# A change to a kernel

A Trainium2 kernel in raw Bass. Each change is traced through the code before it is run; then its result is given, and at the end why.

## The inputs

From the reference program:

~~~python
D_MODEL = 1024
BATCH = 1
SEQ = 512
DEPTH = 1
DEC_BATCH = 8
DEC_SEQ = 8
PAST_LEN = 1024
PAGE_SIZE = 128
N_META = 16
HEAD_DIM = 64
N_HEADS = D_MODEL // 128
N_KV = N_HEADS // 4
Q_PER_KV = N_HEADS // N_KV
WINDOW = 128
ATT_BLOCK = 128
GLA_HEADS = 4
GLA_DK = D_MODEL // 2
GLA_DV = D_MODEL
GLA_HK = GLA_DK // GLA_HEADS
GLA_HV = GLA_DV // GLA_HEADS
GLA_RANK = 16
GLA_TAU = 16.0
GLA_CHUNK = 64
N_GROUPS = 4
EXP_PER_GROUP = 8
N_EXPERTS = N_GROUPS * EXP_PER_GROUP
TOP_K = 2
D_EXPERT = D_MODEL // 4
DN_ALPHA = (2.0 * DEPTH) ** 0.25
DN_BETA = (8.0 * DEPTH) ** -0.25
EPS = 1e-5
IN_WIDTHS = (N_HEADS * HEAD_DIM, N_KV * HEAD_DIM, N_KV * HEAD_DIM, GLA_DK, GLA_DK, GLA_DV, GLA_RANK, GLA_DV, 2 * D_MODEL)
kernel_name = "hybrid_swa_gla_hmoe_decoder_step"
~~~

The reference program's inputs, by name, type and shape:

~~~text
x_prompt: float32 [1, 512, 1024]
x_sample: float32 [8, 8, 1024]
state_swa_k: float32 [1, 8, 128, 2, 64]
state_swa_v: float32 [1, 8, 128, 2, 64]
state_gla: float32 [1, 8, 4, 128, 256]
meta_tokens: float32 [16, 1024]
ln_emb_g: float32 [1024]
ln_emb_b: float32 [1024]
w_in: float32 [1, 1024, 5904]
b_gate: float32 [1, 2048]
attn_sink: float32 [1, 8]
w_alpha2: float32 [1, 16, 512]
b_alpha: float32 [1, 512]
gla_norm_g: float32 [1, 1024]
w_attn_br: float32 [1, 512, 1024]
w_gla_br: float32 [1, 1024, 1024]
w_out: float32 [1, 1024, 1024]
ln1_g: float32 [1, 1024]
ln1_b: float32 [1, 1024]
w_router_group: float32 [1, 1024, 4]
b_router_group: float32 [1, 4]
w_router_expert: float32 [1, 1024, 32]
b_router_expert: float32 [1, 32]
w_exp_gate: float32 [1, 32, 1024, 256]
w_exp_up: float32 [1, 32, 1024, 256]
w_exp_down: float32 [1, 32, 256, 1024]
ln2_g: float32 [1, 1024]
ln2_b: float32 [1, 1024]
~~~

## The kernel

This version passes the check below. Parts that the changes do not touch are left out, as marked.

~~~python
import concourse.bass as bass
from concourse import mybir
from contextlib import ExitStack
P = 128
D = 1024
KC = D // P
SEQ, NB_S, T_S, N_META = 512, 8, 8, 16
NS = NB_S * T_S
TQ = SEQ + NS
T = TQ + N_META
TILES = 5
ROWS = [P, P, P, P, NS]
ROWS_ALL = [P, P, P, P, NS + N_META]
HQ = TQ // 2
HA = T // 2
HEADS, N_KV, HD, WINDOW = 8, 2, 64, 128
GH, HK, HV = 4, 128, 256
CH = 64
NCH = SEQ // CH
RANK = 16
# ... lines 21 to 23 left out
C_Q, C_K, C_V, C_GQ, C_GK, C_GV, C_GA, C_GR, C_GATE = 0, 512, 640, 768, 1280, 1792, 2816, 2832, 3856
# ... lines 25 to 40 left out
    _at += _w
VEC_W = _at
UNITS = [("p", j, pair) for j in range(4) for pair in range(4)] + [("s", bg, kv) for bg in range(2) for kv in range(2)]
def job_order():
# ... lines 45 to 55 stand in the diff
    o += [(("ktok", 0), "V"), (("ktok", 1), "V")]
    o += [(("kbT", x), "A") for x in range(2)]
    n = len(UNITS)
    for u in range(n + 3):
        if u < n:
            o.append((("s", u), "V"))
        if 0 <= u - 2 < n:
            o.append((("pT", u - 2), "A"))
        if 0 <= u - 3 < n:
            o.append((("o", u - 3), "V"))
# ... lines 66 to 75 stand in the diff
            o += [((n, m, x), eng) for m in (2 * y, 2 * y + 1) for x in range(2)]
    for i in range(TILES + 1):
        if i < TILES:
            o += [(("mix", x, i), "V") for x in range(2)]
        if i:
            o += [(("h1T", i - 1, 0), "A"), (("h1T", i - 1, 1), "A"), (("rt", i - 1), "V")]
# ... lines 82 to 90 stand in the diff
    at = {}
    top = 0
    for n, w in (("const", CONST_W), ("vec", VEC_W), ("lng", D), ("lnb", D), ("wrt", KC * 36), ("small", 256),
                 ("ring", (RING + 2) * SLOT), ("hT", KC * T), ("gq", GH * TQ), ("gk", GH * T), ("gv", TILES * D),
                 ("yaT", 4 * TQ), ("osb", TILES * D), ("R", 11200)):
# ... lines 96 to 104 left out
    gla_end = inside("R", [("kem", 2 * 5 * P), ("am", 2 * 5 * 64), ("Sp", 9 * 256), ("s0", 8 * 256), ("kes", 8 * P),
# ... lines 106 to 109 left out
    e1 = inside("R", [("qT", 4 * SEQ), ("qs", 4 * NS), ("kT", T), ("v", TILES * P), ("vm", P), ("vn", 8 * P), ("ktok", 2 * P), ("X", 0)])
    assert inside("X", [("dx", 2 * T), ("dt", 2 * T), ("den", 2 * T)]) <= top
    assert inside("X", [("S", 3 * 512), ("PT", 3 * 512), ("sbk", 8 * P), ("sbv", 8 * P), ("kbT", 8 * P), ("stat", 3 * 16)]) <= top
    assert inside("R", [("sgA", 4 * HQ), ("sgB", 4 * HQ)]) <= top
# ... lines 114 to 123 left out
def decoder_kernel(nc, A, O):
# ... lines 125 to 129 left out
    DRAINS = {}
# ... lines 131 to 139 left out
    with ctx:
        arena_base = -(-nc.sbuf_base // 32) * 32
        ctx.enter_context(nc.sbuf_tensor("arena", [P, AT["end"] // 4], f32))
# ... lines 143 to 156 left out
        def sem(name):
            return ctx.enter_context(nc.semaphore(name))
# ... lines 159 to 174 left out
        lo_r, lo_ln = rounded("hlo_r", [P, 5, T]), rounded("hlo_ln", [P, 3, T])
        gq, gk = sb("gq", [P, GH, TQ]), sb("gk", [P, GH, T])
        sg = sb("gq", [P, 8, TQ])
        gv, ygT = sb("gv", [P, TILES, D]), sb("gv", [P, 8, TQ])
        h, osb, mixT = sb("gv", [P, TILES, D]), sb("osb", [P, TILES, D]), sb("osb", [P, 8, TQ])
# ... lines 180 to 182 left out
        qT, kT, v, vm = sb("qT", [P, 4, SEQ]), sb("kT", [P, T]), sb("v", [P, TILES, P]), sb("vm", [P, P])
        vn, ktok = sb("vn", [P, 8, P]), sb("ktok", [P, 2, P])
        gaT = sb("gaT", [P, T])
        dx, dt_, den = sb("dx", [P, 2, T]), sb("dt", [P, 2, T]), sb("den", [P, 2, T])
        S, PT = sb("S", [P, 3, 512]), sb("PT", [P, 3, 4 * P])
# ... lines 188 to 190 left out
        Sp, s0, kes = sb("Sp", [P, 9, 256]), sb("s0", [P, 8, 256]), sb("kes", [P, 8, P])
# ... lines 192 to 194 left out
        fin, em = small[:, 0:68].rearrange("p (g c) -> p g c", c=17), small[:, 68:104].rearrange("p (g c) -> p g c", c=9)
# ... lines 196 to 205 left out
        w2 = ctx.enter_context(nc.sbuf_tensor("w2", [RANK, GH * HK], f32))
# ... lines 207 to 226 left out
        def bank(key):
            return psum[INDEX[key] % NBANK]
# ... lines 229 to 232 left out
        w2_in = sem("w2_in")
# ... lines 234 to 246 left out
        tables_in = sem("tables_in")
        ln_in = sem("ln_in")
        wchunk = [sem(f"wchunk{n}") for n in range(RING)]
        psum_full = sem("psum_full")
        act_drained = sem("act_drained")
        dve_drained = sem("dve_drained")
# ... lines 253 to 255 left out
        ln_std = sem("ln_std")
        h_hi = sem("h_hi")
        h_split = sem("h_split")
# ... lines 259 to 264 stand in the diff
        log_ready = sem("log_ready")
        dec_ready = sem("dec_ready")
        exp_ready = sem("exp_ready")
# ... lines 268 to 280 left out
        sp_final = sem("sp_final")
        s0_final = sem("s0_final")
# ... lines 283 to 314 left out
        def wait_job(eng, key):
            eng.wait_ge(act_drained if DRAINER[key] == "A" else dve_drained, DRAINS[key])
        def wait_full(eng, key):
            eng.wait_ge(psum_full, INDEX[key] + 1)
        def chunk_parts(n):
            slot = ring[:, CHUNKS.index(n) % RING, :]
            w_in = A["w_in"][0].rearrange("(k p) n -> p k n", p=P)
            place = slot.rearrange("p (k n) -> p k n", n=256)
            y = int(n[-1]) if n[-1].isdigit() else 0
            x = 256 * y
            if n[0] == "q":
                return place, [(place, A["w_q"].rearrange("(k p) n -> p k n", p=P)[:, :, x:x + 256])]
# ... lines 327 to 334 stand in the diff
                return place, [(place, A["w_gla_br"][0].rearrange("(k p) n -> p k n", p=P)[:, :, x:x + 256])]
            wa = A["w_attn_br"][0].rearrange("(v t p) n -> v p t n", v=2, p=HD)
            return place[:, 0:4, :], [(place[HD * kv:HD * kv + HD, 0:4, :], wa[kv][:, :, x:x + 256]) for kv in range(2)]
        def chunk(n):
            return chunk_parts(n)[0]
        def flat(n):
            w, c = KC * (RANK if n == "ga" else 256), CHUNKS.index(n) % RING
            return ring[:, c, 0:w], ring_r[:, c, 0:w], ring_r[:, RING + SPLIT.index(n) % 2, 0:w]
        def parts(n):
            w = RANK if n == "ga" else 256
            _, low, high = flat(n)
            return [ap.rearrange("p (k n) -> p k n", n=w) for ap in (high, low)]
        def wait_split(eng, n):
            eng.wait_ge(w_split, SPLIT.index(n) + 1)
        wo = [sb("gq", [P, KC, 512]), ring[:, RING:RING + 2, :].rearrange("p s (k n) -> p (s k) n", n=512)]
        def wait_chunk(eng, n):
            c = CHUNKS.index(n)
            total = sum(len(chunk_parts(m)[1]) for k, m in enumerate(CHUNKS[:c + 1]) if k % RING == c % RING)
            eng.wait_ge(wchunk[c % RING], 16 * total)
        @block.sync
        def _(sp):
            def wo_half_in(x):
# ... lines 357 to 363 stand in the diff
                for place, src in chunk_parts(n)[1]:
                    sp.dma_start(place, src).then_inc(wchunk[c % RING], 16)
                if n == "gatesA1":
                    wait_job(sp, ("yT", 4, 1))
# ... lines 368 to 370 left out
            def gate_up_in(e, s):
                for half, w in enumerate(("w_exp_gate", "w_exp_up")):
# ... lines 373 to 418 left out
        def _(pool):
            pool.memset(tb[:, :, :], PAD_ROW).then_inc(pad_ready, 1)
            pool.wait_ge(x_in, 16 * 6)
            pool.dma_start(w2[:, :], A["w_alpha2"][0]).then_inc(w2_in, 16)
# ... lines 423 to 450 left out
            pool.wait_ge(qk_ready, GH)
# ... lines 452 to 460 left out
            for g in range(GH):
                if g:
                    pool.wait_ge(s0_out, 16 * g)
# ... lines 464 to 470 stand in the diff
            pool.dma_start(lnb, A["ln1_b"][0].partition_broadcast(P)).then_inc(ln_in, 16)
            wait_job(pool, ("bB", 7, 1))
            for i in range(TILES):
# ... lines 474 to 545 left out
            pool.wait_ge(sp_out, 16 * GH)
            pool.wait_ge(s0_out, 16 * GH)
        @block.scalar
        def _(act):
            chain = [0]
            def link(ins):
                chain[0] += 1
                ins.then_inc(act_chain, 1)
                act.wait_ge(act_chain, chain[0])
# ... lines 555 to 563 left out
            act.dma_start(const[:, 384:CONST_W], A["const"][:, 384:CONST_W]).then_inc(tables_in, 16)
            def drain(key, out, in_, **kw):
                func = kw.pop("func", ACT.Copy)
                wait_full(act, key)
                act.activation(out, in_, func, **kw).then_inc(act_drained, 1)
# ... lines 569 to 574 left out
            for i in range(TILES):
                r = ROWS_ALL[i]
                wait_full(act, ("hT", i, 0))
                for k in range(4):
                    ins = act.activation(hx[:, k, i * P:i * P + r], bank(("hT", i, 0))[:, k * P:k * P + r], ACT.Identity,
# ... lines 580 to 583 left out
            def high(n):
                k = SPLIT.index(n)
                wait_chunk(act, n)
                if k >= 2:
# ... lines 588 to 608 stand in the diff
                act.activation(em[:, g, 0:8], dt_[:, b, 31:512:64], ACT.Exp, scale=1 / 16.0)
                link(act.activation(em[:, g, 8:9], dt_[:, b, TQ + 7:TQ + 8], ACT.Exp, scale=1 / 16.0))
                act.activation(den[:, b, :], dx[:, b, :], ACT.Exp, scale=-1 / 16.0)
                act.activation(dt_[:, b, :], dx[:, b, :], ACT.Exp, scale=1 / 16.0).then_inc(exp_ready, 1)
            def logs(g):
                b = g % 2
                if g >= 2:
                    act.wait_ge(qk_ready, g - 1)
                for x in range(2):
                    key = ("la", g, x)
                    wait_full(act, key)
                    act.activation(dx[:, b, x * HA:x * HA + HA], bank(key)[:, 0:HA], ACT.Identity,
                                   bias=vc("balpha")[:, g:g + 1]).then_inc(act_drained, 1)
                act.wait_ge(act_drained, DRAINS[("la", g, 1)])
# ... lines 623 to 641 stand in the diff
            n = len(UNITS)
            for u in range(n + 2):
                if u < n:
                    kind, a, b = UNITS[u]
                    st = stat[:, u % 3, :]
                    act.wait_ge(max_ready, u + 1)
                    if kind == "p":
                        lo = 0 if a else WINDOW - N_META
                        for kv in range(2):
                            pv = S[:, u % 3, kv * 256 + lo:kv * 256 + 256]
                            act.activation(pv, pv, ACT.Exp, bias=st[:, 2 + kv:3 + kv], accum_out=st[:, 6 + kv:7 + kv])
# ... lines 653 to 658 left out
                if 0 <= w < n:
# ... lines 660 to 662 left out
                    bk = bank(key)[:, :].rearrange("p (a c) -> p a c", a=4)
# ... lines 664 to 671 left out
                        act.activation(pt[:, 0], bk[:, 0], ACT.Copy).then_inc(act_drained, 1)
            wait_job(act, ("o", 19))
            act.wait_ge(out_done, 16 * 6)
            act.wait_ge(spilled, 16 * TILES)
# ... lines 676 to 687 stand in the diff
                    drain(key, osb[0:r, i, g * HV:g * HV + HV], bank(key)[0:r, 0:HV])
                    act.wait_ge(act_drained, DRAINS[key])
                    ins = act.activation(junk[0:r, :], osb[0:r, i, g * HV:g * HV + HV], ACT.Square,
                                         accum_out=ss[0:r, 4 * i + g:4 * i + g + 1])
# ... lines 692 to 702 stand in the diff
                for name, dst, o in (("gA", sgA, 0), ("gB", sgB, 8)):
                    for n in range(4):
                        m, x = 2 * y + n // 2, n % 2
                        if y:
                            wait_job(act, ("bB", m - 2, x))
                        drain((name, m, x), dst[:, n, :], bank((name, m, x))[:, 0:HQ], func=ACT.Sigmoid,
                              bias=vc("bgate")[:, o + m:o + m + 1])
                if y < 3:
                    high(f"gatesA{y + 1}")
                    high(f"gatesB{y + 1}")
            for i in range(TILES + 1):
                if i < TILES:
                    std(1, i)
                if i:
                    r = ROWS[i - 1]
                    for x in range(2):
                        drain(("h1T", i - 1, x), h1T[:, 4 * x:4 * x + 4, (i - 1) * P:(i - 1) * P + r],
                              bank(("h1T", i - 1, x))[:, :].rearrange("p (k c) -> p k c", k=4)[:, :, 0:r])
# ... lines 721 to 729 left out
            def silu(g, s):
                act.wait_ge(gu_full, g + 1)
                act.activation(sil[:, s, :], psum[2 + s][:, 0:F], ACT.Silu).then_inc(silu_done, 1)
# ... lines 733 to 767 left out
        def _(dve):
            chain = [0]
            def link(ins):
                chain[0] += 1
                ins.then_inc(dve_chain, 1)
                dve.wait_ge(dve_chain, chain[0])
# ... lines 774 to 783 left out
            def drain(key, out, in_):
                wait_full(dve, key)
                dve.tensor_copy(out, in_).then_inc(dve_drained, 1)
# ... lines 787 to 789 left out
            for i in range(TILES):
                statistics(h, i, ROWS_ALL[i])
                if i:
                    normalise(0, h, i - 1, ROWS_ALL[i - 1]).then_inc(xn_ready, 1)
            normalise(0, h, TILES - 1, ROWS_ALL[TILES - 1]).then_inc(xn_ready, 1)
            dve.wait_ge(const_in, 16 * 2)
            for i in range(TILES):
                r = ROWS_ALL[i]
                wait_full(dve, ("hT", i, 1))
                cols = slice(i * P, i * P + r)
                for k in range(4):
                    ins = dve.tensor_scalar(hx[:, 4 + k, cols], bank(("hT", i, 1))[:, k * P:k * P + r],
                                            vc("embg")[:, 4 + k:5 + k], vc("embb")[:, 4 + k:5 + k], ALU.mult, ALU.add)
                ins.then_inc(dve_drained, 1)
                wait_job(dve, ("hT", i, 1))
                link(dve.tensor_copy(hT_hi[:, 4:8, cols], hx[:, 4:8, cols]))
                dve.wait_ge(h_hi, i + 1)
                dve.tensor_tensor(hT_lo[:, :, cols], hx[:, :, cols], hT_hi[:, :, cols], ALU.subtract).then_inc(h_split, 1)
            def low(n):
# ... lines 809 to 824 stand in the diff
                link(dve.scalar_tensor_tensor(dx[:, b, :], dx[:, b, :], 0.0, dt_[:, b, :], ALU.min, ALU.subtract))
                link(dve.tensor_tensor_scan(dt_[:, b, :], cst("scan"), dx[:, b, :], 0.0, ALU.mult, ALU.add))
                bp = dt_[:, b, 0:SEQ].rearrange("p (c t) -> p c t", t=CH)
                dve.tensor_tensor(dx[:, b, 0:SEQ].rearrange("p (c t) -> p c t", t=CH), bp,
                                  bp[:, :, 31:32].broadcast_to([P, NCH, CH]), ALU.subtract)
                dve.tensor_tensor(dx[:, b, TQ:T], dt_[:, b, TQ:T], dt_[:, b, TQ + 7:TQ + 8].broadcast_to([P, N_META]),
# ... lines 831 to 833 left out
            def apply_decay(g):
                b = g % 2
                dve.wait_ge(exp_ready, g + 1)
                dve.tensor_copy(fin[:, g, 0:8], dt_[:, b, 63:512:64])
                dve.tensor_copy(fin[:, g, 8:16], dt_[:, b, 519:576:8])
                dve.tensor_copy(fin[:, g, 16:17], dt_[:, b, T - 1:T])
                dve.tensor_copy(gq[:, g, :], dt_[:, b, 0:TQ])
                dve.tensor_copy(gk[:, g, :], den[:, b, :]).then_inc(qk_ready, 1)
            decay(0)
# ... lines 843 to 851 stand in the diff
                    for x in range(2):
                        key = (n, g, x)
                        wait_full(dve, key)
                        c = dst[:, g, x * w:x * w + w]
                        dve.scalar_tensor_tensor(c, bank(key)[:, 0:w], HK ** -0.5 if n == "gq" else 1.0, c, ALU.mult,
                                                 ALU.mult).then_inc(dve_drained, 1)
                    if g % 2:
                        low({("gq", 1): "gk0", ("gq", 3): "gk1", ("gk", 1): "gv0", ("gk", 3): "gv1"}[(n, g)])
            dve.wait_ge(spilled, 16 * TILES)
            for x in range(4):
                for i in range(TILES):
                    r = ROWS_ALL[i]
                    drain(("gv", x, i), gv[0:r, i, 256 * x:256 * x + 256], bank(("gv", x, i))[0:r, 0:256])
                low(("gv2", "gv3", "gr0", "gr1")[x])
            drain(("ktok", 0), ktok[:, 0, :], bank(("ktok", 0))[:, 0:P])
            drain(("ktok", 1), ktok[0:NS, 1, :], bank(("ktok", 1))[0:NS, 0:P])
            n = len(UNITS)
            for u in range(n + 3):
                if u < n:
# ... lines 871 to 874 left out
                    if kind == "p":
                        lo = 0 if a else WINDOW - N_META
                        sv = S[:, u % 3, :].rearrange("p (k c) -> p k c", k=2)[:, :, lo:256]
                        dve.tensor_tensor(sv, bank(key)[:, :].rearrange("p (k c) -> p k c", k=2)[:, :, lo:256],
                                          bias[:, b, :, lo:256], ALU.add).then_inc(dve_drained, 1)
                        m, sink = 2, vc("sink")[:, 2 * b:2 * b + 2]
                    else:
                        sv = S[:, u % 3, 0:136].rearrange("p (k c) -> p k c", k=1)
                        dve.tensor_tensor(sv[:, 0, :], bank(key)[:, 0:136], sbias[:, b, :], ALU.add)\
                           .then_inc(dve_drained, 1)
                        m, sink = 1, vc("ssink")[:, b:b + 1]
                    dve.wait_ge(dve_drained, DRAINS[key])
# ... lines 887 to 891 left out
                if 0 <= w < n:
# ... lines 893 to 898 left out
                    if kind == "p":
                        lo = 0 if a else WINDOW - N_META
                        sv = S[:, w % 3, :].rearrange("p (k c) -> p k c", k=2)[:, :, lo:256]
                        dve.tensor_tensor(sv, sv, st[:, 12:14].rearrange("p (k c) -> p k c", c=1)
                                          .broadcast_to([P, 2, 256 - lo]), ALU.mult).then_inc(p_norm, 1)
# ... lines 904 to 907 left out
                if 0 <= w < n:
                    kind, a, b = UNITS[w]
                    kv = b // 2 if kind == "p" else b
                    rows = slice(HD * kv, HD * kv + HD)
                    src = bank(("o", w))
                    if kind == "p":
                        hl = 2 * (b % 2)
                        drain(("o", w), yaT[rows, hl:hl + 2, a * P:a * P + P],
                              src[rows, 0:2 * P].rearrange("p (x c) -> p x c", x=2))
                    else:
# ... lines 918 to 922 left out
                        ins.then_inc(dve_drained, 1)
# ... lines 924 to 927 left out
            for g in range(GH):
                b = g % 2
                wait_job(dve, ("keT", g, 1))
                if g:
                    wait_full(dve, ("sU", g - 1, 3))
# ... lines 933 to 935 left out
                dve.tensor_copy(qz[:, :].rearrange("p (b r) -> p b r", r=72)[:, :, 0:T_S],
                                gq[:, g, SEQ:TQ].rearrange("p (b t) -> p b t", t=T_S)).then_inc(kes_ready, 1)
                key = ("att", g)
                wait_full(dve, key)
                bk = bank(key)[:, 0:320].rearrange("p (i t) -> p i t", t=64)
                av = am[:, b, :].rearrange("p (i t) -> p i t", t=64)
                dve.tensor_tensor(av[:, 0:4, :], bk[:, 0:4, :],
                                  cst("cmask").rearrange("p (a t) -> p a t", a=1).broadcast_to([P, 4, 64]), ALU.mult)
                dve.tensor_tensor(av[0:NS, 4, :], bk[0:NS, 4, :], cst("smask")[0:NS, :], ALU.mult)\
                   .then_inc(dve_drained, 1)
                if g:
                    wait_full(dve, ("gso", g - 1))
                for c in range(-1, NCH):
                    key = ("U", g, c)
                    wait_full(dve, key)
                    if c < 0:
                        dve.tensor_scalar(Sp[:, 0, :], bank(key)[:, 0:HV], fin[:, g, 16:17], em[:, g, 0:1], ALU.mult,
                                          ALU.mult).then_inc(dve_drained, 1)
                        dve.wait_ge(dve_drained, DRAINS[key])
                    else:
                        if c == 7 and g:
                            dve.wait_ge(sp_out, 16 * g)
                        dve.tensor_tensor(Sp[:, c + 1, :], bank(key)[:, 0:HV], Sp[:, c, :], ALU.add)\
# ... lines 959 to 966 stand in the diff
                dve.wait_ge(s0_in, 16 * (g + 1))
                for x in range(4):
                    key = ("sU", g, x)
                    wait_full(dve, key)
# ... lines 971 to 981 stand in the diff
            link(dve.reciprocal(rr[:, :], rr[:, :]))
            for i in range(TILES):
                r = ROWS[i]
# ... lines 985 to 995 stand in the diff
                    key = ("yT", i, x)
                    wait_full(dve, key)
                    dve.tensor_tensor(ygT[:, 4 * x:4 * x + 4, i * P:i * P + r],
                                      bank(key)[:, :].rearrange("p (k c) -> p k c", k=4)[:, :, 0:r],
                                      sg[:, 4 * x:4 * x + 4, i * P:i * P + r], ALU.mult).then_inc(dve_drained, 1)
            for y in range(4):
                for n in range(4):
# ... lines 1003 to 1005 left out
                    dve.tensor_tensor(sgA[:, n, :], bank(key)[:, 0:HQ], sgA[:, n, :], ALU.mult).then_inc(dve_drained, 1)
                if y < 3:
                    low(f"gatesA{y + 1}")
                for n in range(4):
# ... lines 1010 to 1014 left out
                    link(dve.tensor_tensor(sgB[:, n, :], bank(key)[:, 0:HQ], sgB[:, n, :], ALU.mult))
                    dve.tensor_tensor(mixT[:, m, x * HQ:x * HQ + HQ], sgA[:, n, :], sgB[:, n, :], ALU.add)\
                       .then_inc(dve_drained, 1)
# ... lines 1018 to 1024 left out
            for i in range(TILES + 1):
                if i < TILES:
                    r = ROWS[i]
                    for x in range(2):
# ... lines 1029 to 1031 left out
                        dve.scalar_tensor_tensor(hv, hv, ALPHA, bank(key)[0:r, :], ALU.mult, ALU.add)\
                           .then_inc(dve_drained, 1)
# ... lines 1034 to 1038 left out
                if i:
# ... lines 1040 to 1042 left out
                    dve.tensor_tensor(lg[0:r, i - 1, :], bank(key)[0:r, 0:36], vc("brout")[0:r, :], ALU.add)\
                       .then_inc(dve_drained, 1)
# ... lines 1045 to 1074 left out
            dve.tensor_tensor(v3("M", 32), v3("M", 32), cst("valid").rearrange("p (i b) -> p i b", b=1)
                              .broadcast_to([P, TILES, 32]), ALU.mult).then_inc(mask_ready, 1)
# ... lines 1077 to 1081 left out
            link(dve.tensor_tensor(R["w2"], R["w1"], R["ex"], ALU.mult))
# ... lines 1083 to 1089 left out
            dve.tensor_copy(R["cnt"], bank(key)[:, 0:32]).then_inc(dve_drained, 1)
# ... lines 1091 to 1102 left out
            dve.tensor_copy(R["pos"], bank(("pos",))[:, 0:160]).then_inc(dve_drained, 1)
# ... lines 1104 to 1121 left out
            dve.tensor_copy(lst[0:1, 0:128], bank(key)[0:1, 0:128]).then_inc(dve_drained, 1)
# ... lines 1123 to 1158 left out
            for i in range(TILES + 2):
                if i < TILES:
# ... lines 1161 to 1164 left out
                    dve.tensor_scalar(mv[0:r, i, 0:1], mv[0:r, i, 0:1], -1.0 / D, None, ALU.mult).then_inc(y_sum, 1)
# ... lines 1166 to 1178 left out
        def _(pe):
            def open_bank(key):
                n = INDEX[key]
                if n >= NBANK:
                    wait_job(pe, ORDER[n - NBANK][0])
                return bank(key)
            def full(ins):
                ins.then_inc(psum_full, 1)
            phase = {"lo": lambda k: hT_lo[:, k, :]}
# ... lines 1188 to 1192 left out
            def feature_job(key, w, cols, lo, n):
                bk = open_bank(key)
                m = cols.stop - cols.start
                for kc in range(KC):
                    ins = split_product(bk[0:m, 0:n], (w[0][:, kc, cols], w[1][:, kc, cols]),
                                        (hT_hi[:, kc, lo:lo + n], phase["lo"](kc)[:, lo:lo + n]), kc == 0, kc == KC - 1)
                full(ins)
            def token_job(key, w, cols, i):
                bk = open_bank(key)
                r = ROWS_ALL[i]
                t = slice(i * P, i * P + r)
                for kc in range(KC):
                    ins = split_product(bk[0:r, 0:cols.stop - cols.start], (hT_hi[:, kc, t], hT_lo[:, kc, t]),
                                        (w[0][:, kc, cols], w[1][:, kc, cols]), kc == 0, kc == KC - 1)
                full(ins)
            pe.wait_ge(const_in, 16 * 2)
            for i in range(TILES):
                r = ROWS_ALL[i]
                pe.wait_ge(xn_ready, i + 1)
                for x in range(2):
                    bk = open_bank(("hT", i, x))
                    for k in range(4):
# ... lines 1215 to 1237 stand in the diff
            for g in range(GH):
                for x in range(2):
# ... lines 1240 to 1245 stand in the diff
                        wait_split(pe, f"{n}{g // 2}")
                        w = parts(f"{n}{g // 2}")
                    for x in range(2):
                        feature_job((n, g, x), w, slice(g % 2 * P, g % 2 * P + P), x * wd_, wd_)
            for x in range(4):
                wait_split(pe, f"gv{x}")
                for i in range(TILES):
                    token_job(("gv", x, i), parts(f"gv{x}"), slice(0, 256), i)
            wait_job(pe, ("k", 1))
            full(pe.transpose(open_bank(("ktok", 0))[:, 0:P], kT[:, 384:512], ident[:, :]))
            full(pe.transpose(open_bank(("ktok", 1))[0:NS, 0:P], kT[:, SEQ:TQ], ident[:, :]))
            pe.wait_ge(state_in, 32)
            for x in range(2):
                bk = open_bank(("kbT", x))
                for b in range(4):
                    ins = pe.transpose(bk[:, b * P:b * P + P], sbk[:, 4 * x + b, :], ident[:, :])
                full(ins)
            def scores(u):
                kind, a, b = UNITS[u]
                bk = open_bank(("s", u))
                if kind == "p":
                    rows = slice(HD * (b // 2), HD * (b // 2) + HD)
# ... lines 1268 to 1299 left out
            def values(u):
# ... lines 1301 to 1303 left out
                kv = b // 2 if kind == "p" else b
                rows = bk[HD * kv:HD * kv + HD, :]
                cols = slice(HD * kv, HD * kv + HD)
                if kind == "p":
                    for x in range(2):
                        pt = PT[:, u % 3, x * 256:x * 256 + 256]
                        out = rows[:, x * P:x * P + P]
                        if a:
                            pe.matmul(out, v[:, a - 1, cols], pt[:, 0:P], start=True, stop=False)
                        else:
                            pe.matmul(out, vm[0:N_META, cols], pt[0:N_META, 0:P], start=True, stop=False)
                        ins = pe.matmul(out, v[:, a, cols], pt[:, P:2 * P], start=False, stop=True)
                else:
                    pt = PT[:, u % 3, :]
                    for bb in range(4):
                        s = 4 * a + bb
                        o = rows[:, 32 * bb:32 * bb + 32]
                        pe.matmul(o, sbv[:, s, cols], pt[:, 32 * bb:32 * bb + 32], start=True, stop=False)
                        ins = pe.matmul(o, vn[0:T_S, s, cols], pt[0:T_S, P + 32 * bb:P + 32 * bb + 32], start=False,
                                        stop=True)
                full(ins)
# ... lines 1325 to 1327 left out
            for u in range(n + 3):
                if u < n:
                    scores(u)
                if 0 <= u - 2 < n:
# ... lines 1332 to 1337 stand in the diff
                bk = open_bank(("keT", g, 0))
                for i in range(4):
                    ins = pe.transpose(bk[:, i * P:i * P + P], gk[:, g, i * P:i * P + P], ident[:, :])
                full(ins)
                full(pe.transpose(open_bank(("keT", g, 1))[0:NS + N_META, 0:P], gk[:, g, SEQ:T], ident[:, :]))
                bk = open_bank(("att", g))
                for c in range(NCH):
                    r, i = 64 * (c % 2), c // 2
                    pe.matmul(bk[r:r + 64, 64 * i:64 * i + 64], gk[:, g, CH * c:CH * c + CH], gq[:, g, CH * c:CH * c + CH],
                              start=True, stop=True)
                full(pe.matmul(bk[0:NS, 256:320], gk[:, g, SEQ:TQ], gq[:, g, SEQ:TQ], start=True, stop=True))
                wait_job(pe, ("keT", g, 1))
                gcol = slice(g * HV, g * HV + HV)
                for c in range(-1, NCH):
                    bk = open_bank(("U", g, c))
                    if c < 0:
                        ins = pe.matmul(bk[:, 0:HV], kem[NS:NS + N_META, b, 4, :], gv[NS:NS + N_META, 4, gcol], start=True,
                                        stop=True)
                    else:
                        r = 64 * (c % 2)
# ... lines 1358 to 1365 stand in the diff
                        pe.matmul(bk[r:r + 64, 0:HV], am[r:r + 64, b, 64 * i:64 * i + 64], gv[r:r + 64, i, gcol],
                                  start=True, stop=False)
                        ins = pe.matmul(bk[r:r + 64, 0:HV], gq[:, g, CH * c:CH * c + CH], Sp[:, c, :], start=False,
                                        stop=True)
                    full(ins)
                pe.wait_ge(s0_in, 16 * (g + 1))
                pe.wait_ge(kes_ready, g + 1)
                bk = open_bank(("gso", g))
                pe.matmul(bk[0:NS, 0:HV], am[0:NS, b, 256:320], gv[0:NS, 4, gcol], start=True, stop=False)
                for s in range(8):
                    ins = pe.matmul(bk[0:NS, 0:HV], qz[:, 64 * s:64 * s + 64], s0[:, s, :], start=False, stop=(s == 7))
                full(ins)
                for x in range(4):
                    bk = open_bank(("sU", g, x))
                    for s in range(2):
# ... lines 1381 to 1394 stand in the diff
                for x in range(2):
                    bk = open_bank(("yT", i, x))
                    for k in range(4):
# ... lines 1398 to 1404 stand in the diff
                    wait_split(pe, f"gates{n}{y}")
# ... lines 1406 to 1411 stand in the diff
                        bk = open_bank(("b" + n, m, x))
                        for kc in range(nk):
                            ins = pe.matmul(bk[:, 0:HQ], w[:, kc, cols], src[:, kc, x * HQ:x * HQ + HQ],
                                            start=(kc == 0), stop=(kc == nk - 1))
                        full(ins)
# ... lines 1417 to 1420 left out
            for i in range(TILES + 1):
                if i < TILES:
                    r = ROWS[i]
                    for x in range(2):
                        w = wo[x]
                        bk = open_bank(("mix", x, i))
# ... lines 1427 to 1429 left out
                        full(ins)
# ... lines 1431 to 1534 left out
    for kv in range(2):
# ... lines 1536 to 1557 left out
def kernel(**inputs):
# ... lines 1559 to 1581 left out
    A = {n: nc.dram_tensor(f"in_{n}", a.shape, _mybir.dt.from_np(a.dtype), kind="ExternalInput").ap()
# ... lines 1583 to 1588 left out
~~~

## The check

Each version is built for the chip and then run in the instruction-level simulator with its race detector on. The run must end, and the outputs must be finite and agree with the reference within bounds. A version can fail by a data race, a semaphore race, a deadlock, NaN or inf, wrong values, a read of memory that it has not written, or a refusal by the build. The simulator fills memory that was never written with NaN and refuses most reads of bytes that still belong to an earlier tile.

## Change 1, to the kernel above

~~~diff
--- before.py
+++ after.py
@@ -45,11 +45,11 @@
     o = []
     for i in range(TILES):
         o += [(("hT", i, 0), "A"), (("hT", i, 1), "V")]
+    o += [(("ga", x), "V") for x in range(2)]
+    o += [(("la", g, x), "A") for g in range(GH) for x in range(2)]
     o += [(("q", t, x), "A") for t in range(4) for x in range(2)]
     o += [(("k", x), "A") for x in range(2)]
     o += [(("v", i), "V") for i in range(TILES)]
-    o += [(("ga", x), "V") for x in range(2)]
-    o += [(("la", g, x), "A") for g in range(GH) for x in range(2)]
     o += [(("gq", g, x), "V") for g in range(GH) for x in range(2)]
     o += [(("gk", g, x), "V") for g in range(GH) for x in range(2)]
     o += [(("gv", x, i), "V") for x in range(4) for i in range(TILES)]
@@ -66,10 +66,12 @@
     for g in range(GH):
         o += [(("keT", g, 0), "A"), (("keT", g, 1), "A"), (("att", g), "V")]
         o += [(("U", g, c), "V") for c in range(-1, NCH)]
+        if g:
+            o += [(("gr", t, x), "A") for t in (g - 1, g + 3) for x in range(2)]
         o += [(("go", g, i), "A") for i in range(4)]
         o += [(("gso", g), "A")]
         o += [(("sU", g, x), "V") for x in range(4)]
-    o += [(("gr", t, x), "A") for t in range(8) for x in range(2)]
+    o += [(("gr", t, x), "A") for t in (3, 7) for x in range(2)]
     o += [(("yT", i, x), "V") for i in range(TILES) for x in range(2)]
     for y in range(4):
         for n, eng in (("gA", "A"), ("gB", "A"), ("bA", "V"), ("bB", "V")):
@@ -82,9 +84,9 @@
     o += [(("cnt",), "V"), (("pos",), "V"), (("lst",), "V")]
     return o
 def weight_chunks():
-    return ([("q0", ("q", 1, 1)), ("q1", ("q", 3, 1)), ("kv", ("v", 4)), ("ga", ("ga", 1)),
+    return ([("ga", ("ga", 1)), ("q0", ("q", 1, 1)), ("q1", ("q", 3, 1)), ("kv", ("v", 4)),
              ("gq0", ("gq", 1, 1)), ("gq1", ("gq", 3, 1)), ("gk0", ("gk", 1, 1)), ("gk1", ("gk", 3, 1))]
-            + [(f"gv{x}", ("gv", x, 4)) for x in range(4)] + [(f"gr{x}", ("gr", 2 * x + 1, 1)) for x in range(4)]
+            + [(f"gv{x}", ("gv", x, 4)) for x in range(4)] + [(f"gr{x}", ("gr", x + 4, 1)) for x in range(4)]
             + [(n + str(y), (job, 2 * y + 1, 1)) for y in range(4)
                for n, job in (("gatesA", "gA"), ("gatesB", "gB"), ("brA", "bA"), ("brB", "bB"))])
 def layout():
@@ -259,6 +261,8 @@
         w_hi = sem("w_hi")
         w_split = sem("w_split")
         lo_moved = sem("lo_moved")
+        state_scaled = sem("state_scaled")
+        new_added = sem("new_added")
         wo_in = [sem("wo_in0"), sem("wo_in1")]
         spilled = sem("spilled")
         h_back = sem("h_back")
@@ -327,8 +331,11 @@
             if n == "ga":
                 place = slot[:, 0:KC * RANK].rearrange("p (k n) -> p k n", n=RANK)
                 return place, [(place, w_in[:, :, C_GA:C_GA + RANK])]
-            cols = {"kv": C_K, "gq": C_GQ, "gk": C_GK, "gv": C_GV, "gr": C_GR, "gatesA": C_GATE, "gatesB": C_GATE + D}
+            cols = {"kv": C_K, "gq": C_GQ, "gk": C_GK, "gv": C_GV, "gatesA": C_GATE, "gatesB": C_GATE + D}
             name = n if n == "kv" else n[:-1]
+            if name == "gr":
+                return place, [(place[:, :, P * i:P * i + P], w_in[:, :, C_GR + P * (y + 4 * i):C_GR + P * (y + 4 * i) + P])
+                               for i in range(2)]
             if name in cols:
                 return place, [(place, w_in[:, :, cols[name] + x:cols[name] + x + 256])]
             if name == "brB":
@@ -357,7 +364,7 @@
                 sp.dma_start(wo[x], A["w_out"][0].rearrange("(k p) n -> p k n", p=P)[:, :, 512 * x:512 * x + 512])\
                   .then_inc(wo_in[x], 16)
             for c, n in enumerate(CHUNKS):
-                if c == 1:
+                if c == 2:
                     sp.wait_ge(x_in, 16 * 6)
                 if c >= RING:
                     wait_full(sp, LAST_USE[c - RING][1])
@@ -464,7 +471,12 @@
                 pool.dma_start(s0[:, :, :], A["state_gla"][0][:, g].rearrange("b k v -> k b v")).then_inc(s0_in, 16)
                 pool.wait_ge(sp_final, g + 1)
                 pool.dma_start(O[4][0, 0, g], Sp[:, 8, :]).then_inc(sp_out, 16)
-                pool.wait_ge(s0_final, g + 1)
+                for x in range(4):
+                    wait_job(pool, ("sU", g, x))
+                    sv = s0[:, 2 * x:2 * x + 2, :]
+                    pool.tensor_tensor(sv, sv, fin[:, g, 8 + 2 * x:10 + 2 * x].rearrange("p (b c) -> p b c", c=1)
+                                       .broadcast_to([P, 2, HV]), ALU.mult).then_inc(s0_final, 1)
+                pool.wait_ge(s0_final, 4 * (g + 1))
                 pool.dma_start(O[7][0][:, g].rearrange("b k v -> k b v"), s0[:, :, :]).then_inc(s0_out, 16)
             wait_full(pool, ("gB", 7, 1))
             pool.dma_start(lng, A["ln1_g"][0].partition_broadcast(P)).then_inc(ln_in, 16)
@@ -588,21 +600,15 @@
                     wait_full(act, dict(LAST_USE)[SPLIT[k - 2]])
                 src, _, dst = flat(n)
                 act.activation(dst, src, ACT.Copy).then_inc(w_hi, 1)
+            high("ga")
             high("q0")
-            high("q1")
-            act.wait_ge(tables_in, 16)
-            for t in range(4):
-                if t == 2:
-                    high("kv")
+            def drain_q(t):
                 drain(("q", t, 0), qT[:, t, 0:HQ], bank(("q", t, 0))[:, 0:HQ], scale=HD ** -0.5)
                 wait_full(act, ("q", t, 1))
                 act.activation(qT[:, t, HQ:SEQ], bank(("q", t, 1))[:, 0:SEQ - HQ], ACT.Copy, scale=HD ** -0.5)
                 act.activation(qs[:, :, t * T_S:t * T_S + T_S],
                                bank(("q", t, 1))[:, SEQ - HQ:HQ].rearrange("p (b t) -> p b t", t=T_S), ACT.Copy,
                                scale=HD ** -0.5).then_inc(act_drained, 1)
-            high("ga")
-            for x in range(2):
-                drain(("k", x), kT[:, x * HA:x * HA + HA], bank(("k", x))[:, 0:HA])
             def exps(g):
                 b = g % 2
                 act.wait_ge(dec_ready, g + 1)
@@ -623,19 +629,24 @@
                 link(act.activation(dt_[:, b, :], dx[:, b, :], ACT.Abs))
                 link(act.activation(dt_[:, b, :], dt_[:, b, :], ACT.Exp, scale=-1.0))
                 act.activation(dt_[:, b, :], dt_[:, b, :], ACT.Ln, bias=1.0).then_inc(log_ready, 1)
-            high("gq0")
-            high("gq1")
-            for g in range(2):
-                logs(g)
-            for g in range(2):
-                exps(g)
+            logs(0)
+            high("q1")
+            logs(1)
+            exps(0)
+            drain_q(0)
+            exps(1)
+            drain_q(1)
+            high("kv")
             logs(2)
-            high("gk0")
+            drain_q(2)
             exps(2)
             logs(3)
-            high("gk1")
+            drain_q(3)
             exps(3)
-            for n in ("gv0", "gv1", "gv2", "gv3", "gr0", "gr1"):
+            high("gq0")
+            for x in range(2):
+                drain(("k", x), kT[:, x * HA:x * HA + HA], bank(("k", x))[:, 0:HA])
+            for n in ("gq1", "gk0", "gk1", "gv0", "gv1", "gv2", "gv3", "gr0", "gr1"):
                 high(n)
             for x in range(2):
                 drain(("kbT", x), kbT[:, 4 * x:4 * x + 4, :], bank(("kbT", x))[:, :].rearrange("p (k c) -> p k c", k=4))
@@ -676,12 +687,19 @@
             act.activation(lo_r, hT_lo[:, 0:5, :], ACT.Copy)
             act.activation(lo_ln, hT_lo[:, 5:8, :], ACT.Copy).then_inc(lo_moved, 1)
             act.wait_ge(lo_moved, 1)
+            def output_gate(t):
+                for x in range(2):
+                    drain(("gr", t, x), sg[:, t, x * HQ:x * HQ + HQ], bank(("gr", t, x))[:, 0:HQ], func=ACT.Silu)
             for g in range(GH):
                 if g >= 2:
                     act.wait_ge(kes_ready, g - 1)
                 drain(("keT", g, 0), kem[:, g % 2, 0:4, :], bank(("keT", g, 0))[:, :].rearrange("p (k c) -> p k c", k=4))
                 r = ROWS_ALL[4]
                 drain(("keT", g, 1), kem[0:r, g % 2, 4, :], bank(("keT", g, 1))[0:r, 0:P])
+                if g:
+                    output_gate(g - 1)
+                    output_gate(g + 3)
+                    high(("gr2", "gr3", "gatesA0")[g - 1])
                 for i in range(5):
                     key = ("go", g, i) if i < 4 else ("gso", g)
                     r = ROWS[i]
@@ -692,11 +710,9 @@
             ins.then_inc(ss_ready, 1)
             act.wait_ge(rms_ready, 1)
             act.activation(rr[:, :], rr[:, :], ACT.Sqrt).then_inc(ss_ready, 1)
-            for t in range(8):
-                for x in range(2):
-                    drain(("gr", t, x), sg[:, t, x * HQ:x * HQ + HQ], bank(("gr", t, x))[:, 0:HQ], func=ACT.Silu)
-                if t % 2:
-                    high(("gr2", "gr3", "gatesA0", "gatesB0")[t // 2])
+            output_gate(3)
+            output_gate(7)
+            high("gatesB0")
             act.wait_ge(sp_out, 16 * GH)
             act.wait_ge(s0_out, 16 * GH)
             for y in range(4):
@@ -809,16 +825,12 @@
                 dve.wait_ge(w_hi, SPLIT.index(n) + 1)
                 src, dst, high = flat(n)
                 dve.tensor_tensor(dst, src, high, ALU.subtract).then_inc(w_split, 1)
-            for n in ("q0", "q1", "kv", "ga"):
-                low(n)
-            dve.wait_ge(tables_in, 16)
-            for i in range(TILES):
-                r = ROWS_ALL[i]
-                drain(("v", i), v[0:r, i, :], bank(("v", i))[0:r, 0:P])
-            low("gq0")
+            low("ga")
+            low("q0")
             for x in range(2):
                 drain(("ga", x), gaT[0:RANK, x * HA:x * HA + HA], bank(("ga", x))[0:RANK, 0:HA])
-            low("gq1")
+            low("q1")
+            dve.wait_ge(tables_in, 16)
             def decay(g):
                 b = g % 2
                 dve.wait_ge(log_ready, g + 1)
@@ -843,9 +855,15 @@
             decay(1)
             apply_decay(0)
             apply_decay(1)
+            low("kv")
             for g in range(2, 4):
                 decay(g)
                 apply_decay(g)
+            low("gq0")
+            for i in range(TILES):
+                r = ROWS_ALL[i]
+                drain(("v", i), v[0:r, i, :], bank(("v", i))[0:r, 0:P])
+            low("gq1")
             dve.wait_ge(qk_ready, GH)
             for n, dst, w in (("gq", gq, HQ), ("gk", gk, HA)):
                 for g in range(GH):
@@ -959,8 +977,9 @@
                            .then_inc(dve_drained, 1)
                         dve.wait_ge(dve_drained, DRAINS[key])
                         if c < NCH - 1:
-                            link(dve.tensor_scalar(Sp[:, c + 1, :], Sp[:, c + 1, :], fin[:, g, c:c + 1],
-                                                   em[:, g, c + 1:c + 2], ALU.mult, ALU.mult))
+                            dve.tensor_scalar(Sp[:, c + 1, :], Sp[:, c + 1, :], fin[:, g, c:c + 1],
+                                              em[:, g, c + 1:c + 2], ALU.mult, ALU.mult).then_inc(state_scaled, 1)
+                            dve.wait_ge(state_scaled, 7 * g + c + 1)
                         else:
                             dve.tensor_scalar(Sp[:, 8, :], Sp[:, 8, :], fin[:, g, 7:8], None, ALU.mult)\
                                .then_inc(sp_final, 1)
@@ -971,11 +990,8 @@
                     sv = s0[:, 2 * x:2 * x + 2, :]
                     dve.tensor_tensor(sv, bank(key)[:, :].rearrange("p (b c) -> p b c", b=2), sv, ALU.add)\
                        .then_inc(dve_drained, 1)
-                    dve.wait_ge(dve_drained, DRAINS[key])
-                    ins = dve.tensor_tensor(sv, sv, fin[:, g, 8 + 2 * x:10 + 2 * x].rearrange("p (b c) -> p b c", c=1)
-                                            .broadcast_to([P, 2, HV]), ALU.mult)
-                    if x == 3:
-                        ins.then_inc(s0_final, 1)
+                if g:
+                    low(("gr2", "gr3", "gatesA0")[g - 1])
             dve.wait_ge(ss_ready, 1)
             dve.tensor_scalar(rr[:, :], ss[:, :], 1.0 / HV, EPS, ALU.mult, ALU.add).then_inc(rms_ready, 1)
             dve.wait_ge(ss_ready, 2)
@@ -985,11 +1001,10 @@
                 ov = osb[0:r, i, :].rearrange("p (g c) -> p g c", g=GH)
                 dve.tensor_tensor(ov, ov, rr[0:r, 4 * i:4 * i + 4].rearrange("p (g c) -> p g c", c=1)
                                   .broadcast_to([r, GH, HV]), ALU.mult).then_inc(y_norm, 1)
-            for t in range(8):
+            for t in (0, 4, 1, 5, 2, 6, 3, 7):
                 wait_job(dve, ("gr", t, 1))
                 link(dve.tensor_scalar(sg[:, t, :], sg[:, t, :], vc("normg")[:, t:t + 1], None, ALU.mult))
-                if t % 2:
-                    low(("gr2", "gr3", "gatesA0", "gatesB0")[t // 2])
+            low("gatesB0")
             for i in range(TILES):
                 r = ROWS[i]
                 for x in range(2):
@@ -1215,23 +1230,10 @@
                         c = (4 * x + k) * P
                         ins = pe.transpose(bk[:, k * P:k * P + r], h[0:r, i, c:c + P], ident[0:r, 0:r])
                     full(ins)
-            for t in range(4):
-                if t % 2 == 0:
-                    wait_split(pe, f"q{t // 2}")
-                    w = parts(f"q{t // 2}")
-                for x in range(2):
-                    if t == 0:
-                        pe.wait_ge(h_split, 5 if x else 3)
-                    feature_job(("q", t, x), w, slice(t % 2 * P, t % 2 * P + P), x * HQ, HQ)
-            wait_split(pe, "kv")
-            w = parts("kv")
-            for x in range(2):
-                feature_job(("k", x), w, slice(0, P), x * HA, HA)
-            for i in range(TILES):
-                token_job(("v", i), w, slice(P, 2 * P), i)
             wait_split(pe, "ga")
             w = parts("ga")
             for x in range(2):
+                pe.wait_ge(h_split, 5 if x else 3)
                 feature_job(("ga", x), w, slice(0, RANK), x * HA, HA)
             wait_job(pe, ("ga", 1))
             pe.wait_ge(w2_in, 16)
@@ -1240,6 +1242,18 @@
                     bk = open_bank(("la", g, x))
                     full(pe.matmul(bk[:, 0:HA], w2[0:RANK, g * P:g * P + P], gaT[0:RANK, x * HA:x * HA + HA], start=True,
                                    stop=True))
+            for t in range(4):
+                if t % 2 == 0:
+                    wait_split(pe, f"q{t // 2}")
+                    w = parts(f"q{t // 2}")
+                for x in range(2):
+                    feature_job(("q", t, x), w, slice(t % 2 * P, t % 2 * P + P), x * HQ, HQ)
+            wait_split(pe, "kv")
+            w = parts("kv")
+            for x in range(2):
+                feature_job(("k", x), w, slice(0, P), x * HA, HA)
+            for i in range(TILES):
+                token_job(("v", i), w, slice(P, 2 * P), i)
             for n, wd_ in (("gq", HQ), ("gk", HA)):
                 for g in range(GH):
                     if g % 2 == 0:
@@ -1332,6 +1346,13 @@
                     turn(u - 2)
                 if 0 <= u - 3 < n:
                     values(u - 3)
+            phase["lo"] = lambda k: lo_r[:, k, :] if k < 5 else lo_ln[:, k - 5, :]
+            def output_gate(y):
+                pe.wait_ge(lo_moved, 1)
+                wait_split(pe, f"gr{y}")
+                for n, t in enumerate((y, y + 4)):
+                    for x in range(2):
+                        feature_job(("gr", t, x), parts(f"gr{y}"), slice(n * P, n * P + P), x * HQ, HQ)
             for g in range(GH):
                 b = g % 2
                 wait_job(pe, ("gk", g, 1))
@@ -1358,8 +1379,12 @@
                         ins = pe.matmul(bk[:, 0:HV], kem[r:r + 64, b, c // 2, :], gv[r:r + 64, c // 2, gcol], start=True,
                                         stop=True)
                     full(ins)
-                pe.wait_ge(sp_final, g + 1)
+                if g:
+                    output_gate(g - 1)
                 for i in range(4):
+                    if i == 0:
+                        wait_job(pe, ("U", g, -1))
+                    pe.wait_ge(state_scaled, 7 * g + 2 * i + 1)
                     bk = open_bank(("go", g, i))
                     for c in (2 * i, 2 * i + 1):
                         r = 64 * (c % 2)
@@ -1381,14 +1406,7 @@
                         ins = pe.matmul(bk[:, s * HV:s * HV + HV], kes[0:NS, 2 * x + s, :], gv[0:NS, 4, gcol], start=True,
                                         stop=True)
                     full(ins)
-            pe.wait_ge(lo_moved, 1)
-            phase["lo"] = lambda k: lo_r[:, k, :] if k < 5 else lo_ln[:, k - 5, :]
-            for t in range(8):
-                if t % 2 == 0:
-                    wait_split(pe, f"gr{t // 2}")
-                    w = parts(f"gr{t // 2}")
-                for x in range(2):
-                    feature_job(("gr", t, x), w, slice(t % 2 * P, t % 2 * P + P), x * HQ, HQ)
+            output_gate(3)
             for i in range(TILES):
                 r = ROWS[i]
                 pe.wait_ge(y_norm, i + 1)
@@ -1398,7 +1416,6 @@
                         c = (4 * x + k) * P
                         ins = pe.transpose(bk[:, k * P:k * P + r], osb[0:r, i, c:c + P], ident[0:r, 0:r])
                     full(ins)
-            wait_job(pe, ("yT", 4, 1))
             for y in range(4):
                 blocks = [(m, x, slice(m % 2 * P, m % 2 * P + P)) for m in (2 * y, 2 * y + 1) for x in range(2)]
                 for n in ("A", "B"):
@@ -1406,6 +1423,8 @@
                     for m, x, cols in blocks:
                         feature_job(("g" + n, m, x), parts(f"gates{n}{y}"), cols, x * HQ, HQ)
                 for n, src, nk in (("A", yaT, 4), ("B", ygT, 8)):
+                    if n == "B":
+                        wait_job(pe, ("yT", 4, 1))
                     wait_chunk(pe, f"br{n}{y}")
                     w = chunk(f"br{n}{y}")
                     for m, x, cols in blocks:
~~~

### Trace

1. Hunks in order.
- `job_order`: `ga`, `la` move ahead of `q`, `k`, `v`; the `gr` jobs are spread into heads 1 to 3, with 3 and 7 last.
- `weight_chunks`: `ga` first; `gr{x}` last use is `("gr", x+4, 1)`.
- Semaphores `state_scaled`, `new_added`.
- `chunk_parts`: `gr` is two 128-column DMAs.
- SP: the `x_in` wait moves to c == 2.
- Pool: scales `s0` itself; `s0_final` counts 4 per head.
- ACT: `ga`, `q0` split first; `drain_q(t)` is interleaved with `logs` and `exps`; the `tables_in` wait goes; `output_gate` drains run inside the head loop.
- DVE: `ga` drained first, `v` later; `Sp` scaling increments `state_scaled`; `s0` scaling is removed; `low` of gr2, gr3, gatesA0 moves into the loop; the `sg` scaling order changes.
- PE: `ga`, `la`, then `q`, `k`, `v`; `output_gate` in the loop; `go` waits on `state_scaled`; the `yT` wait moves before branch B.

2. PE against `job_order`. Indices: `hT` 0..9, `ga` 10, 11, `la` 12..19, `q` 20..27, `k` 28, 29, `v` 30..34. PE issues `ga`, `la` (g, then x), `q`, `k`, `v`. `wait_full` uses `INDEX[key] + 1`, so production matches the list.

3. DVE against the list. Up to `gv` its drains are `hT`, `ga`, `v`, `gq`, `gk`, `gv`, the same as the V jobs. The count agrees.

4. ACT against the list. The A jobs are five `hT`, then la(0,0)..la(3,1), then q(0,0)..q(3,1), then `k`. With base 5 from `hT`, list positions are la(0,0)=6, la(0,1)=7, la(1,0)=8, la(1,1)=9, la(2,0)=10, la(2,1)=11, la(3,0)=12, la(3,1)=13, q(0,0)=14. The code runs `logs(0)`, `high("q1")`, `logs(1)`, `exps(0)`, `drain_q(0)`, `exps(1)`, `drain_q(1)`, `high("kv")`, `logs(2)`. Actual `act_drained` values are la0: 6, 7; la1: 8, 9; q0: 10, 11; q1: 12, 13; la2: 14, 15. The engine drains out of list order. Does that matter? `wait_job` is `eng.wait_ge(act_drained ..., DRAINS[key])`, one counter for all A jobs. The lines that fill `DRAINS` are left out; the diff does not touch them. The kernel before the change drained A jobs exactly in list order: `q`, `k`, then `logs(0..3)`.

5. Consequence on PE. `open_bank` waits for `ORDER[n - NBANK]`. PSUM has eight banks, so with `NBANK` 8, q(2,0) has n = 24, takes bank 0, and waits for job 16, la(2,0), which also has bank 0. Counted in list order, that threshold is 10. `act_drained` reaches 10 at the q(0,0) drain, while la(2,0) is still unread. Can PE be there? First trips: q(0,0) n = 20 waits la(0,0), 6, true; q(1,1) n = 23 waits la(1,1), 9, true. `wait_split` for q1 is met by `low("q1")`, issued before `decay(0)`. Nothing else holds q(2,0).

6. ACT meanwhile runs `exps(1)`, `drain_q(1)`, `high("kv")`, and only then `wait_full(act, ("la", 2, 0))` and the Identity read of bank 0. That wait needs `psum_full` 17, true long ago. So the PE write of q(2,0) and the ACT read of la(2,0) touch the same bank and quadrants with no ordering. q(2,1), n = 25, against la(2,1) has threshold 11, met by q(0,1), with the same fault. q(3,0) against la(3,0), threshold 12, is met by q(1,0).

7. Is there an edge forcing the reader first? `logs(2)` starts with `act.wait_ge(qk_ready, 1)`, which only delays the reader. PE has no wait on `log_ready`. No printed line closes it.

8. The same counter inside `logs(2)`: `act.wait_ge(act_drained, DRAINS[("la", 2, 1)])` asks for 11 with the counter at 13 before the Identity write. The next instruction, Abs, reads `dx`. The Trainium skill's Vector engine page reports same-engine read-after-write without a semaphore as unsafe, a ScalarE accumulator result included. That is a second unordered pair, RAW on `dx[:, 0, :]`.

9. Could it deadlock instead? Thresholds are lower than actual values, so these waits pass early. `drain_q(0)` needs q(0,0), which needs la(0,0) drained: true. A cycle would need a much smaller `NBANK`. With 8, none is found.

10. `tables_in` on ACT. The seen load covers `const[:, 384:]`; ACT uses `vc("balpha")`, from `vec`, as `vc("embg")` was used under `const_in` on DVE. DVE keeps `tables_in` before `cst("scan")`. No fault visible.

11. `sg` over `gq`/`gk`. At g = 1, `sg[:, 0]` covers head 0 of `gq`, and `sg[:, 4]` covers `gk` columns 0..575, inside head 0 (0..591). At g = 3, `sg[:, 6]` covers 1152..1727; head 3 starts at 1776. PE's earlier readers finish in order before `gr` is full, and `kes_ready` covers the DVE `qz` read. Closed.

12. `state_scaled`: `go` i reads Sp[2i] and Sp[2i+1]; the latter is scaled at c = 2i, value 7g + 2i + 1. For i = 3 that is 7g + 7, the head's last. Sp[0] is covered by `wait_job(pe, ("U", g, -1))`. Holds.

13. Pool `s0`: it waits for each `sU` drain, operands are all in SBUF, and the store waits for 4(g+1). `broadcast_to` of `fin` is a plain source. The later load waits for `s0_out`. Closed.

14. Head-loop ACT order is keT, gr(g-1), gr(g+3), go, gso, matching the list. Split buffers: gr2 waits for gr0's last use ("gr",4,1), issued before it. The final order 3, 7 also agrees. `sg` scaling in 0, 4, 1, 5, ... follows rising counts.

15. Weighing: the only finding is that `drain_q(0)` and `drain_q(1)` run ahead of `logs(2)` while one counter stands for list order. It is met early, in the Identity read of la(2,*) against q(2,*), plus the `dx` pair, on every schedule. Wrong values could follow, but the race detector should speak first. The remaining doubt is the unseen filling of `DRAINS`. Forecast: a data race.

Verdict before the run: it fails with a data race (chance of passing: 13 in 100).

### Result

The version failed with a data race.

~~~text
PsumBankConflict: PSUM bank conflict (core 0): Activation READ(bank0) and the earlier PE WRITE(bank0) both use PSUM bank 0, partitions 0-31, and nothing orders them: the earlier instruction is PE instruction #213 and engine Activation is only synchronized with PE instructions through #192.
Prior Instruction I-3232 :  PE Matmult out=[dt.float32@bank0_set:[[512, 128], [1, 288]]] in=[dt.float32r@hT_10_58_set+3552:[[4736, 128], [1, 288]], dt.float32r@ring_9_57_set+5632:[[12288, 128], [1, 128]]] start_tensor_calc=False stop_tensor_calc=False tile_size=(128, 128) tile_position=(0, 0) 
Current Instruction I-871 : ACT Activation wait:S[psum_full]>=17 out=[dt.float32@dx_32_80_set:[[1184, 128], [1, 296]]] in=[dt.float32@bank0_set:[[512, 128], [1, 296]], dt.float32@vec_2_50_set+12:[[90, 128], [1, 1]], 1, 0] func=ActivationFunctionType.Identity  update:S[act_drained]++1
~~~

## Trying a fix

Steps 4 to 6: Activation's `psum_full` >= 17 read is la(2,0); PE instruction #213 is q(2,0), both in bank 0, released early by the shared `act_drained`. The repair gives `job_order` and PE the order in which ACT drains, which keeps the interleaving.

~~~diff
--- before.py
+++ after.py
@@ -47,6 +47,6 @@
         o += [(("hT", i, 0), "A"), (("hT", i, 1), "V")]
     o += [(("ga", x), "V") for x in range(2)]
-    o += [(("la", g, x), "A") for g in range(GH) for x in range(2)]
-    o += [(("q", t, x), "A") for t in range(4) for x in range(2)]
+    o += [((n, j, x), "A") for n, j in (("la", 0), ("la", 1), ("q", 0), ("q", 1), ("la", 2), ("q", 2), ("la", 3), ("q", 3))
+          for x in range(2)]
     o += [(("k", x), "A") for x in range(2)]
     o += [(("v", i), "V") for i in range(TILES)]
@@ -1238,15 +1238,15 @@
             wait_job(pe, ("ga", 1))
             pe.wait_ge(w2_in, 16)
-            for g in range(GH):
+            for n, j in (("la", 0), ("la", 1), ("q", 0), ("q", 1), ("la", 2), ("q", 2), ("la", 3), ("q", 3)):
+                if n == "q" and j % 2 == 0:
+                    wait_split(pe, f"q{j // 2}")
+                    w = parts(f"q{j // 2}")
                 for x in range(2):
-                    bk = open_bank(("la", g, x))
-                    full(pe.matmul(bk[:, 0:HA], w2[0:RANK, g * P:g * P + P], gaT[0:RANK, x * HA:x * HA + HA], start=True,
+                    if n == "q":
+                        feature_job(("q", j, x), w, slice(j % 2 * P, j % 2 * P + P), x * HQ, HQ)
+                        continue
+                    bk = open_bank(("la", j, x))
+                    full(pe.matmul(bk[:, 0:HA], w2[0:RANK, j * P:j * P + P], gaT[0:RANK, x * HA:x * HA + HA], start=True,
                                    stop=True))
-            for t in range(4):
-                if t % 2 == 0:
-                    wait_split(pe, f"q{t // 2}")
-                    w = parts(f"q{t // 2}")
-                for x in range(2):
-                    feature_job(("q", t, x), w, slice(t % 2 * P, t % 2 * P + P), x * HQ, HQ)
             wait_split(pe, "kv")
             w = parts("kv")
~~~

The list, PE and ACT now agree: q(2,0) has index 22 and waits for la(1,0), while la(2,0) has index 20 and waits for la(0,0). The `dx` wait inside `logs` becomes exact too. PE now stands at `q0` and `q1` before later `la` jobs, but neither split needs those, so no cycle appears. The head loop, never reached before, could hide another fault. A pass is likely. Chance of passing: 77 in 100.

The patched version passed the check.

By the printed code the list, PE and ACT now agree on one order, and the run shows that the hunks behind the old stopping point pass together; no hunk was tested alone, and the patched version was not run on a chip. The patch cures the fault. It gives up one part of the change: the `la` jobs of heads 2 and 3 no longer precede all `q` jobs on PE. No further place to mend shows.

## Why change 1 failed

The deciding rule, that a threshold on a shared counter covers a job only if the job drains no later than its place among that engine's jobs in the list, comes from the code: `wait_job` tests `act_drained` against `DRAINS[key]`. Before the change ACT drained `q`, `k` and `logs(0..3)` exactly as listed, and that protected these lines.

A run on the chip could go wrong, depending on timing: the Trainium skill's PSUM page has a TensorE write against a ScalarE read of one bank and quadrant raise an error, with wrong reads, and the matmul could also overwrite undrained data.

The trace in hindsight. Steps 4 to 6 decided it. One sentence of step 9 is false: "Thresholds are lower than actual values, so these waits pass early" fails for `q`. ("q", 0, 0) has threshold 14 but drains at 10, ("q", 1, 1) has 17 against 13; those waits pass late, though none closes a cycle. The second fault in step 8 is sound by the code but was not run in isolation; the patched version lacks it, since la(2,1) becomes 15 in both list and engine. The result settles step 5's assumed eight banks for this pair, and agrees with list-order filling of `DRAINS`, whose lines are left out. Step 10 rested partly on unseen loads of `vec`.

To carry over. When a change interleaves drains on an engine whose jobs share one completion counter, number the drains in the engine's real order and compare each with its position among that engine's jobs in the list, above all for each job whose bank the job `NBANK` places later reuses. A job that drains later than its position is not covered by its threshold.
